# A change to a kernel

A Trainium2 kernel in Tile. Each change is traced through the code before it is run; then its result is given, and at the end why.

## The inputs

From the reference program:

~~~python
D_MODEL = 2048
BATCH = 1
SEQ = 256
DEPTH = 1
D_MIX = D_MODEL
DA_WIDTH = D_MIX // 2
DA_HEADS = 8
DA_HEAD_V = DA_WIDTH // DA_HEADS
DA_HEAD_QK = DA_HEAD_V // 2
GLA_WIDTH = D_MIX - DA_WIDTH
GLA_HEADS = 4
GLA_KEY_DIM = GLA_WIDTH // 2
GLA_HEAD_K = GLA_KEY_DIM // GLA_HEADS
GLA_HEAD_V = GLA_WIDTH // GLA_HEADS
GLA_GATE_RANK = 16
GLA_GATE_NORMALIZER = 16.0
GLA_CHUNK = 64
Q_BLOCK = 128
D_FF = ((8 * D_MODEL // 3 + 255) // 256) * 256
CONV_WIDTH = 3
NORM_EPS = 1e-6
N_MOD = 6
PROJ_SIZES = (DA_WIDTH, DA_WIDTH, DA_WIDTH,
              GLA_KEY_DIM, GLA_KEY_DIM, GLA_WIDTH,
              GLA_WIDTH, GLA_GATE_RANK)
N_PROJ = sum(PROJ_SIZES)
PROJ_SPLITS = tuple(int(s) for s in np.cumsum(PROJ_SIZES)[:-1])
kernel_name = "hybrid_diffattn_gla_convffn_adaln"
_drawn_inputs = setup_inputs
def setup_inputs(seed: int = 0) -> dict:
    key = jax.random.key(seed)
    ks = jax.random.split(key, 20)
    n = jax.random.normal
    f = jnp.float32
    return {
        "x": n(ks[0], (BATCH, SEQ, D_MODEL), f),
        "c": n(ks[1], (BATCH, D_MODEL), f),
        "w_ada": n(ks[2], (DEPTH, D_MODEL, N_MOD * D_MODEL), f) * D_MODEL ** -0.5,
        "b_ada": n(ks[3], (DEPTH, N_MOD * D_MODEL), f) * 0.02,
        "g_mix_norm": 1.0 + 0.02 * n(ks[4], (DEPTH, D_MODEL), f),
        "w_in": n(ks[5], (DEPTH, D_MODEL, N_PROJ), f) * D_MODEL ** -0.5,
        "diff_lambda": 0.1 * n(ks[6], (DEPTH, 4, DA_HEAD_QK), f),
        "g_diff_subln": 1.0 + 0.02 * n(ks[7], (DEPTH, DA_HEAD_V), f),
        "w_gk_up": n(ks[8], (DEPTH, GLA_GATE_RANK, GLA_KEY_DIM), f) * GLA_GATE_RANK ** -0.5,
        "b_gk": 0.02 * n(ks[9], (DEPTH, GLA_KEY_DIM), f),
        "g_gla_norm": 1.0 + 0.02 * n(ks[10], (DEPTH, GLA_HEAD_V), f),
        "w_o": n(ks[11], (DEPTH, D_MIX, D_MODEL), f) * D_MIX ** -0.5,
        "g_ffn_norm": 1.0 + 0.02 * n(ks[12], (DEPTH, D_MODEL), f),
        "w_up": n(ks[13], (DEPTH, D_MODEL, 2 * D_FF), f) * D_MODEL ** -0.5,
        "w_conv": n(ks[14], (DEPTH, CONV_WIDTH, D_FF), f) * CONV_WIDTH ** -0.5,
        "b_conv": 0.02 * n(ks[15], (DEPTH, D_FF), f),
        "w_down": n(ks[16], (DEPTH, D_FF, D_MODEL), f) * D_FF ** -0.5,
        "g_final": 1.0 + 0.02 * n(ks[17], (D_MODEL,), f),
    }
def setup_inputs(seed=0):
    import zlib
    import numpy as np
    out = dict(_drawn_inputs(seed))
    spreads = {}
    factors = {'g_mix_norm': 4.398,
     'g_diff_subln': 62.624,
     'b_gk': 23.42,
     'g_gla_norm': 31.189,
     'g_ffn_norm': 13.275,
     'b_conv': 21.309,
     'g_final': 23.784}
    for name, (base, spread) in spreads.items():
        noise = np.random.default_rng([zlib.crc32(name.encode()), seed]).standard_normal(out[name].shape)
        drawn = base * np.exp(spread * noise) if base else spread * noise
        out[name] = __import__('jax').numpy.asarray(drawn.astype(out[name].dtype))
    for name, factor in factors.items():
        out[name] = (out[name] * factor).astype(out[name].dtype)
    return out
~~~

## The kernel

This version passes the check below. Parts that the changes do not touch are left out, as marked.

~~~python
import math
from contextlib import ExitStack
import concourse.bass as bass
from concourse import mybir
from concourse._compat import with_exitstack
F32 = mybir.dt.float32
F32R = mybir.dt.float32r
BF16 = mybir.dt.bfloat16
U8 = mybir.dt.uint8
AF = mybir.ActivationFunctionType
ALU = mybir.AluOpType
AX = mybir.AxisListType
P = 128
T = 256
NTB = T // P
D = 2048
KT = D // P
KGROUPS = (2, 4, 4, 6)
DA_HEADS = 8
GLA_HEADS = 4
D_FF = 5632
NCH = D_FF // 512
FT = D_FF // P
EPS = 1e-6
DA_SCALE = 64 ** -0.5
GLA_SCALE = 128 ** -0.5
LAM_INIT = 0.8 - 0.6 * math.exp(-0.3 * 0)
NLEV = 7
R_K, R_LAST, R_LATER, R_WO, R_SP, R_UP = 1.2, 0.8, 0.5, 0.5, 1.0, 0.2
F_GLA, F_DA0, F_DA1 = 1.8, 1.5, 1.6
TAIL_O = 0
UGROUPS = (4, 4, 8)
NSP = 7
NK = 9
FIRST_PE = (1, 3, 15)
C_DQ, C_DK, C_DV, C_GQ, C_GK, C_GV, C_GG, C_LOW = 0, 1024, 2048, 3072, 3584, 4096, 5120, 6144
@with_exitstack
def tile_decoder_layer(
    ctx: ExitStack, tc, x, c, w_ada, b_ada, g_mix_norm, w_in, diff_lambda, g_diff_subln,
    w_gk_up, b_gk, g_gla_norm, w_o, g_ffn_norm, w_up, w_conv, b_conv, w_down, g_final, out,
):
    nc = tc.nc
    PSUM = bass.MemoryType.PSUM
    V, A, G, PE = nc.vector, nc.scalar, nc.gpsimd, nc.tensor
    const = ctx.enter_context(tc.tile_pool(name="const", bufs=1))
    xpool = ctx.enter_context(tc.tile_pool(name="xpool", bufs=1))
    accp = ctx.enter_context(tc.tile_pool(name="accp", bufs=2))
    stage = ctx.enter_context(tc.tile_pool(name="stage", bufs=1))
    ktp = ctx.enter_context(tc.tile_pool(name="ktp", bufs=8))
    RAW, WH, WL = 5, 3, 3
# ... lines 51 to 54 left out
    w_down_v = w_down[0].rearrange("(kt p) n -> p kt n", p=P)
    def kt_tile(name):
        return ktp.tile([P, 2, 2, T], F32R, tag="kt", name=name)
    bg, credit, rate = [], [0.0], [0.0]
    fg, fcredit, frate = [], [0.0], [0.0]
    def fstep():
        while fg:
            if next(fg[0], "end") != "end":
                return
            fg.pop(0)
    def fdrain():
        while fg:
            fstep()
    def step():
        while bg:
            if next(bg[0][1], "end") != "end":
                return
            bg.pop(0)
    def drain(name):
        while any(n == name for n, _ in bg):
            step()
    def load_unit(view, kt, c0):
        credit[0] += rate[0]
        while credit[0] >= 1.0:
            credit[0] -= 1.0
            step()
        fcredit[0] = fcredit[0] + frate[0] if fg else 0.0
        while fcredit[0] >= 1.0:
            fcredit[0] -= 1.0
            fstep()
        raw = stage.tile([P, 2, 512], F32, tag="raw", name="raw", bufs=RAW)
        nc.sync.dma_start(out=raw, in_=view[:, kt:kt + 2, c0:c0 + 512])
        h = stage.tile([P, 2, 512], F32R, tag="wh", name="wh", bufs=WH)
        l = stage.tile([P, 2, 512], F32R, tag="wl", name="wl", bufs=WL)
        A.activation(h, raw, AF.Copy)
        V.tensor_tensor(l, raw, h, op=ALU.subtract)
        return h, l
    def b_block(ps, view, c0, kts, xt, first, last, done=None, tail=0):
        units = kts[::2]
        groups = [[kt] for kt in units[:len(units) - tail]] + ([units[-tail:]] if tail else [])
        for gi, group in enumerate(groups):
            ws = [(kt, *load_unit(view, kt, c0)) for kt in group]
            seq = [(kt, h, l, j, m) for kt, h, l in ws for j in range(2) for m in range(4)]
            if len(group) > 1:
                seq.sort(key=lambda x: x[4] // 2)
            for kt, h, l, j, m in seq:
                k = kt + j
                ms = slice(m * P, (m + 1) * P)
                for i, (w, xx) in enumerate(((h, 0), (h, 1), (l, 0))):
                    PE.matmul(
                        ps[:, m * T:(m + 1) * T], w[:, j, ms], xt[k][:, xx, :],
                        start=(first and k == kts[0] and m % 2 == 0 and i == 0),
                        stop=(last and k == kts[-1] and m % 2 == 1 and i == 2),
                        skip_group_check=True,
                    )
                if done and k == kts[-1] and m % 2:
                    done(m - 1)
                    done(m)
    def a_block(ps, view, c0, kts, xt, first, last, tbs=(0, 1)):
        for kt in kts[::2]:
            h, l = load_unit(view, kt, c0)
            for j in range(2):
                k = kt + j
                for tb in tbs:
                    tsl = slice(tb * P, (tb + 1) * P)
                    for i, (w, xx) in enumerate(((h, 0), (l, 0), (h, 1))):
                        PE.matmul(
                            ps[:, tb * 512:(tb + 1) * 512], xt[k][:, xx, tsl], w[:, j, :],
                            start=(first and k == kts[0] and i == 0),
                            stop=(last and k == kts[-1] and i == 2),
                            skip_group_check=True,
                        )
    ident = const.tile([P, P], F32, name="ident")
    G.memset(ident, 0.0)
    G.affine_select(out=ident, in_=ident, compare_op=ALU.not_equal, fill=1.0, base=0,
                    pattern=[[-1, P]], channel_multiplier=1)
    ones = const.tile([P, P], F32, name="ones")
    V.memset(ones, 1.0)
    EPSN = {P: 0, T: 1, D: 2}
    epsn = const.tile([P, 3], F32, name="epsn")
    for n, i in EPSN.items():
        V.memset(epsn[:, i:i + 1], n * EPS)
    def exp_ln_tables():
        tc.keep_in_program_order(A.preload_act_table_set("natural_log_exp_and_others"))
    def rsqrt_m2(dst, src, n, t):
        A.activation(dst, src, AF.Ln, bias=epsn[:, EPSN[n]:EPSN[n] + 1])
        A.activation(dst, dst, AF.Exp, scale=-0.5)
        V.tensor_tensor(t, dst, dst, op=ALU.mult)
        V.scalar_tensor_tensor(t, src, n * EPS, t, op0=ALU.add, op1=ALU.mult)
        V.scalar_tensor_tensor(dst, t, -3.0, dst, op0=ALU.add, op1=ALU.mult)
    vecs = [c[0], g_mix_norm[0], g_ffn_norm[0]]
    cols = const.tile([P, 3 * KT], F32, name="cols")
    bcol = const.tile([P, 6 * KT], F32, name="bcol")
    nconv = const.tile([P, 4, FT], F32, name="nconv")
    xT = xpool.tile([P, KT, T], F32, name="xT")
    s2 = const.tile([P, KT], F32, name="s2")
    sh2 = const.tile([P, KT], F32, name="sh2")
    gt1 = const.tile([P, KT], F32, name="gt1")
    gt2 = const.tile([P, KT], F32, name="gt2")
    w_ada4 = w_ada_v.rearrange("p kt (s n) -> p kt s n", n=D)
    CK, GM, GF = 0, KT, 2 * KT
    def ada_gen(segs, width, c0, finish, psp, on_pe=()):
        n = width * len(segs)
        per = 1024 // n
        acc = accp.tile([P, n], F32, tag="acc", name="acc")
        ps, began = None, False
        n_end = sum(k in on_pe for k in (KT - 2, KT - 1)) // 2 * 2
        if on_pe:
            ps = psp().tile([P, 512], F32, tag="ms", name="ps_mod")
        def columns(src, col):
            for i in range(n // P):
                PE.matmul(ps[:, i:i + 1], src[:, i * P:(i + 1) * P], col, start=(not began and i == 0),
                          stop=False, skip_group_check=True)
        for kt in range(0, KT, per):
            raw = stage.tile([P, per, n], F32, tag="raw", name="raw_a", bufs=RAW)
# ... lines 170 to 185 left out
            if kt + per == KT - n_end or kt + per == KT and not n_end:
                if not on_pe:
                    ps = psp().tile([P, 512], F32, tag="ms", name="ps_mod")
# ... lines 189 to 192 left out
    def mod_cols(s_out, sh_out, seg, g_off, k0, n):
        def finish(ps):
            a, b = k0, k0 + n
            V.tensor_tensor(sh_out[:, a:b], ps[:, 0:n], bcol[:, seg * KT + a:seg * KT + b], op=ALU.add)
            V.tensor_tensor(s_out[:, a:b], ps[:, n:2 * n],
                            bcol[:, (seg + 1) * KT + a:(seg + 1) * KT + b], op=ALU.add)
            V.scalar_tensor_tensor(s_out[:, a:b], s_out[:, a:b], 1.0, cols[:, g_off + a:g_off + b],
                                   op0=ALU.add, op1=ALU.mult)
        return finish
    def gate_cols(dst, seg, hf):
        def finish(ps):
            V.tensor_tensor(dst[:, hf * 8:(hf + 1) * 8], ps[:, 0:8],
                            bcol[:, seg * KT + hf * 8:seg * KT + (hf + 1) * 8], op=ALU.add)
        return finish
    def norm_T(tmp, rst, s_col, sh_col, k0, name, gran):
        res = kt_tile(name)
        val = tmp.tile([P, 2, T], F32, tag="xv", name="xv", bufs=2)
        for j in range(0, 2, gran):
            js = slice(j, j + gran)
            V.tensor_tensor(val[:, js], xT[:, k0 + j:k0 + j + gran],
                            rst.unsqueeze(1).to_broadcast([P, gran, T]), op=ALU.mult)
            for i in range(j, j + gran):
                k = k0 + i
                A.activation(val[:, i], val[:, i], AF.Identity, scale=s_col[:, k:k + 1], bias=sh_col[:, k:k + 1])
            A.activation(res[:, 0, js], val[:, js], AF.Copy)
            V.tensor_tensor(res[:, 1, js], val[:, js], res[:, 0, js], op=ALU.subtract)
        return [res[:, :, i] for i in range(2)]
    p1 = ExitStack()
    c1 = p1.enter_context(tc.tile_pool(name="c1", bufs=1))
    prj = p1.enter_context(tc.tile_pool(name="prj", bufs=1))
    t1 = p1.enter_context(tc.tile_pool(name="t1", bufs=1))
    psm = p1.enter_context(tc.tile_pool(name="psm", bufs=2, space=PSUM))
    pss = p1.enter_context(tc.tile_pool(name="pss", bufs=4, space=PSUM))
    tc.keep_in_program_order(A.preload_act_table_set("silu_and_others"))
    colst = t1.tile([3 * KT, P], F32, tag="w4", name="colst", bufs=3)
    bst = t1.tile([6 * KT, P], F32, tag="w4", name="bst", bufs=3)
    for i, v in enumerate(vecs):
        (nc.sync, nc.scalar, nc.scalar)[i].dma_start(
            out=colst[i * KT:(i + 1) * KT], in_=v.rearrange("(r p) -> r p", p=P))
    nc.scalar.dma_start(out=bst, in_=b_ada[0].rearrange("(r p) -> r p", p=P))
    ps = pss.tile([P, 512], F32, tag="ms", name="ps_cols")
    PE.transpose(ps[:, 0:3 * KT], colst, ident[0:3 * KT, 0:3 * KT])
    V.tensor_copy(cols, ps[:, 0:3 * KT])
    A.activation(cols[:, CK:CK + KT], cols[:, CK:CK + KT], AF.Silu)
    exp_ln_tables()
    V.tensor_scalar(cols[:, GM:GM + 2 * KT], cols[:, GM:GM + 2 * KT], -0.5 * math.sqrt(D), None, op0=ALU.mult)
    ps = pss.tile([P, 512], F32, tag="ms", name="ps_bcol")
    PE.transpose(ps[:, 0:6 * KT], bst, ident[0:6 * KT, 0:6 * KT])
    A.activation(bcol, ps[:, 0:6 * KT], AF.Copy)
    xtok = [[ktp.tile([P, D // 2], F32, tag="kt", name=f"xtok{tb}{hf}") for hf in range(2)] for tb in range(NTB)]
    for tb in range(NTB):
        for hf in range(2):
            nc.scalar.dma_start(out=xtok[tb][hf], in_=x[0, tb * P:(tb + 1) * P, hf * 1024:(hf + 1) * 1024])
    s1 = c1.tile([P, KT], F32, name="s1")
    sh1 = c1.tile([P, KT], F32, name="sh1")
    causal = c1.tile([P, NTB, T], BF16, name="causal")
    wlowh = c1.tile([P, KT, 16], F32R, name="wlowh")
    wlowl = c1.tile([P, KT, 16], F32R, name="wlowl")
    gdiff = c1.tile([P, P], F32, name="gdiff")
    ggla = c1.tile([P, T], F32, name="ggla")
    lam2 = c1.tile([P, 2], F32, name="lam2")
    neglam = c1.tile([P, 1], F32, name="neglam")
    identh = c1.tile([P, DA_HEADS, P], BF16, name="identh")
    cmat = c1.tile([P, NLEV + 2, P], F32R, name="cmat")
    masks = c1.tile([P, NLEV, P], U8, name="masks")
    lowT = c1.tile([32, T], F32, name="lowT")
    def setup_consts():
        dlam = t1.tile([P, 6, 64], F32, tag="w4", name="dlam", bufs=3)
        dl2 = dlam[:, 4:6]
        wlow = t1.tile([P, KT, 16], F32, tag="w4", name="wlow", bufs=3)
        cz = t1.tile([P, NTB, T], F32, tag="w4", name="cz", bufs=3)
        nc.scalar.dma_start(out=wlow, in_=w_in_v[:, :, C_LOW:C_LOW + 16])
        nc.scalar.dma_start(out=gdiff, in_=g_diff_subln[0].partition_broadcast(P))
        nc.scalar.dma_start(out=ggla, in_=g_gla_norm[0].partition_broadcast(P))
        nc.scalar.dma_start(out=dlam[:, 0:4], in_=diff_lambda[0].partition_broadcast(P))
        A.activation(wlowh, wlow, AF.Copy)
        V.tensor_tensor(wlowl, wlow, wlowh, op=ALU.subtract)
        V.tensor_scalar(gdiff, gdiff, -0.5 * (1.0 - LAM_INIT) * math.sqrt(P), None, op0=ALU.mult)
        V.tensor_scalar(ggla, ggla, -0.5 * GLA_SCALE * math.sqrt(T), None, op0=ALU.mult)
        G.memset(lowT, 1.0)
        V.tensor_tensor(dl2, dlam[:, 0:4:2], dlam[:, 1:4:2], op=ALU.mult)
        V.tensor_reduce(lam2, dl2, axis=AX.X, op=ALU.add)
        A.activation(lam2, lam2, AF.Exp)
        V.tensor_tensor(neglam, lam2[:, 1:2], lam2[:, 0:1], op=ALU.subtract)
        V.tensor_scalar(neglam, neglam, -LAM_INIT, None, op0=ALU.add)
        for tb in range(NTB):
            G.iota(cz[:, tb], pattern=[[1, T]], base=-tb * P, channel_multiplier=-1,
                   allow_small_or_imprecise_dtypes=True)
            G.affine_select(out=cz[:, tb], in_=cz[:, tb], compare_op=ALU.is_ge, fill=-1e30,
                            base=tb * P, pattern=[[-1, T]], channel_multiplier=1)
        V.tensor_copy(causal, cz)
        for h in range(DA_HEADS):
            V.tensor_scalar(identh[:, h], ident, 2.0 ** -(h + 1) / DA_SCALE, None, op0=ALU.mult)
        for l in range(NLEV + 2):
            cf = t1.tile([P, P], F32, tag="w4", name="cf", bufs=3)
            G.memset(cf, 1.0)
            if l < NLEV:
                h = 1 << l
                nb = P // (2 * h)
                v = cf.rearrange("p (n two h) -> p n two h", two=2, h=h)
                f, s = v[:, :, 0, :], v[:, :, 1, :]
# ... lines 294 to 308 left out
        for l in range(NLEV):
            h = 1 << l
            nb = P // (2 * h)
            mf = t1.tile([P, P], F32, tag="w4", name="mf", bufs=3)
# ... lines 313 to 315 left out
            G.affine_select(out=s, in_=s, compare_op=ALU.is_ge, fill=0.0, base=0,
                            pattern=[[-2 * h, nb], [0, h]], channel_multiplier=1)
            G.affine_select(out=s, in_=s, compare_op=ALU.is_ge, fill=0.0, base=h - 1,
                            pattern=[[2 * h, nb], [0, h]], channel_multiplier=-1)
            V.tensor_copy(masks[:, l], mf)
    BLOCKS = [
        ("gk", C_GK, True), ("gq", C_GQ, True), ("gv0", C_GV, False), ("gv1", C_GV + 512, False),
        ("gg0", C_GG, False), ("gg1", C_GG + 512, False),
        ("dq0", C_DQ, True), ("dk0", C_DK, True), ("dv0", C_DV, False),
        ("dq1", C_DQ + 512, True), ("dk1", C_DK + 512, True), ("dv1", C_DV + 512, False),
    ]
    BLOCKS, LATER = BLOCKS[:NK], BLOCKS[NK:]
    pj = {n: prj.tile([P, 1024], F32, name=f"pj_{n}") for n, _, _ in BLOCKS}
    def silu_gates():
        for hp in range(2):
            A.activation(pj[f"gg{hp}"], pj[f"gg{hp}"], AF.Silu)
        exp_ln_tables()
        for hp in range(2):
            gv = pj[f"gg{hp}"].rearrange("p (a b) -> p a b", b=T)
            V.tensor_tensor(gv, gv, ggla.unsqueeze(1).to_broadcast([P, 4, T]), op=ALU.mult)
    lsh = c1.tile([P, NTB, 512], F32R, name="lsh")
    lsl = c1.tile([P, NTB, 512], F32R, name="lsl")
    def log_decay():
        wgk = t1.tile([32, 512], F32, tag="w4", name="wgk", bufs=3)
        G.memset(wgk, 0.0)
        nc.scalar.dma_start(out=wgk[0:16], in_=w_gk_up[0])
        nc.scalar.dma_start(out=wgk[16:17], in_=b_gk[0:1, :])
        for tb in range(NTB):
            ps = pss.tile([P, 512], F32, tag="ms", name="ps_z")
            PE.matmul(ps, lowT[:, tb * P:(tb + 1) * P], wgk, start=True, stop=True)
            e = t1.tile([P, 512], F32, tag="w4", name="lse", bufs=3)
            m = t1.tile([P, 512], F32, tag="w4", name="lsm", bufs=3)
            A.activation(e, ps, AF.Abs)
            V.tensor_scalar(m, ps, 0.0, None, op0=ALU.min)
            A.activation(e, e, AF.Exp, scale=-1.0)
            A.activation(e, e, AF.Ln, bias=1.0)
            V.tensor_tensor(m, m, e, op=ALU.subtract)
            A.activation(lsh[:, tb], m, AF.Copy)
            V.tensor_tensor(lsl[:, tb], m, lsh[:, tb], op=ALU.subtract)
    def finish_T(ps, dst, xi):
        n = ps.shape[1] // T
        pv = ps.rearrange("p (n t) -> p n t", t=T)
        A.activation(dst[:, 0, xi:xi + n], pv, AF.Copy)
        V.tensor_tensor(dst[:, 1, xi:xi + n], pv, dst[:, 0, xi:xi + n], op=ALU.subtract)
    Ws, gates_ready = {}, []
    def gla_a(hd):
        hp, hh = hd // 2, hd % 2
        if hd % 2 == 0:
            W = [t1.tile([P, 4, NTB, P], F32, tag=f"W{i}", name=f"W{i}") for i in range(2)]
        else:
            W = [prj.tile([P, 4, NTB, P], F32, tag=f"pj_{n}", name=f"W_{n}") for n in ("dk1", "dv1")]
        hsl = slice(hd * P, (hd + 1) * P)
        for tb in range(NTB):
            for half in range(2):
                ps = pss.tile([P, 512], F32, tag="ms", name="ps_e")
# ... lines 371 to 390 left out
        for tb, src in ((0, kv), (1, qv)):
# ... lines 392 to 394 left out
    def gla_b(hd):
        W = Ws[hd]
# ... lines 397 to 399 left out
        at = t1.tile([P, 3, P], F32, tag="at", name="at", bufs=2)
        a01 = at[:, 0:2]
        for e in range(0, NLEV + 1, 2):
            ps = pss.tile([P, 512], F32, tag="ms", name="ps_a")
# ... lines 404 to 417 left out
        pc = pss.tile([P, 512], F32, tag="ms", name="ps_c")
# ... lines 419 to 421 left out
        po = pss.tile([P, 512], F32, tag="ms", name="ps_o")
# ... lines 423 to 427 left out
        ss, rr, rt = (t1.tile([P, NTB], F32, tag=f"ogs{i}", name=f"ogs{i}", bufs=2) for i in range(3))
        sq = t1.tile([P, T], F32, tag="ogq", name="ogq", bufs=2)
        for tb in range(NTB):
# ... lines 431 to 436 left out
        for tb in range(NTB):
# ... lines 438 to 440 left out
    def gla_T(hd):
        hp, hh = hd // 2, hd % 2
        mixT[4 + hd] = kt_tile(f"mixT{4 + hd}")
        pt = pss.tile([P, 512], F32, tag="ms", name="ps_t")
        for i in range(2):
            for tb in range(NTB):
                c0 = tb * 512 + hh * T + i * P
                PE.transpose(pt[:, i * T + tb * P:i * T + (tb + 1) * P], pj[f"gg{hp}"][:, c0:c0 + P], ident)
        finish_T(pt, mixT[4 + hd], 0)
    da_st = {}
    def da_a(h):
        b, hb = h // 4, h % 4
        q, k = pj[f"dq{b}"], pj[f"dk{b}"]
        st = t1.tile([P, NTB, 8], F32, tag="st", name="st", bufs=3)
        pt = prj.tile([P, NTB, 2, T], F32, tag=("pj_gv0", "pj_gv1")[h % 2], name="pt")
        ps = [pss.tile([P, 512], F32, tag="ms", name=f"ps_s{m}") for m in range(2)]
# ... lines 457 to 475 left out
    def da_b(h):
# ... lines 477 to 479 left out
        pd_ps = pss.tile([P, 512], F32, tag="ms", name="ps_pd")
        V.reciprocal(st[:, :, 4:6], st[:, :, 2:4])
        V.scalar_tensor_tensor(st[:, :, 6:7], st[:, :, 5:6], neglam[:, 0:1], st[:, :, 2:3],
                               op0=ALU.mult, op1=ALU.mult)
        for tb in range(NTB):
            n = (tb + 1) * P
            V.scalar_tensor_tensor(ptile[:, tb, 0, 0:n], ptile[:, tb, 1, 0:n], st[:, tb, 6:7],
                                   ptile[:, tb, 0, 0:n], op0=ALU.mult, op1=ALU.add)
        for i, (tb, kb) in enumerate(((0, 0), (1, 0), (1, 1))):
            PE.transpose(pd_ps[:, i * P:(i + 1) * P], ptile[:, tb, 0, kb * P:(kb + 1) * P], ident)
        pdT = t1.tile([P, 3, P], F32, tag="at", name="pdT", bufs=2)
        A.activation(pdT, pd_ps[:, 0:384].rearrange("p (a b) -> p a b", b=P), AF.Copy)
        yield
        po = pss.tile([P, 512], F32, tag="ms", name="ps_od")
        v0, v1 = (v[:, tb * 512 + hb * P:tb * 512 + (hb + 1) * P] for tb in range(2))
        PE.matmul(po[:, 0:P], pdT[:, 0], v0, start=True, stop=True, skip_group_check=True)
        PE.matmul(po[:, P:2 * P], pdT[:, 1], v0, start=False, stop=False, skip_group_check=True)
        PE.matmul(po[:, P:2 * P], pdT[:, 2], v1, start=False, stop=True, skip_group_check=True)
        yield
        o = pj[f"dq{b}"][:, hb * T:(hb + 1) * T].rearrange("p (t n) -> p t n", t=NTB)
        sq = t1.tile([P, P], F32, tag="odq", name="odq", bufs=1)
        ss, rr, rt = (t1.tile([P, NTB], F32, tag=f"ods{i}", name=f"ods{i}", bufs=2) for i in range(3))
        for tb in range(NTB):
            A.activation(sq, po[:, tb * P:(tb + 1) * P], AF.Square, scale=st[:, tb, 4:5],
                         accum_out=ss[:, tb:tb + 1])
        rsqrt_m2(rr, ss, P, rt)
        V.tensor_tensor(rr, rr, st[:, :, 4], op=ALU.mult)
        for tb in range(NTB):
            V.scalar_tensor_tensor(o[:, tb], po[:, tb * P:(tb + 1) * P], rr[:, tb:tb + 1], gdiff,
                                   op0=ALU.mult, op1=ALU.mult)
        yield
    def da_T(hp):
        b, hb = hp // 2, hp % 2 * 2
        mixT[hp] = kt_tile(f"mixT{hp}")
        pt = pss.tile([P, 512], F32, tag="ms", name="ps_ot")
        for i in range(2):
            for tb in range(NTB):
                c0 = (hb + i) * T + tb * P
                PE.transpose(pt[:, i * T + tb * P:i * T + (tb + 1) * P], pj[f"dq{b}"][:, c0:c0 + P], ident)
        finish_T(pt, mixT[hp], 0)
    psp = [pss]
    def get_ps():
        return psp[0]
    KG = [list(range(sum(KGROUPS[:g]), sum(KGROUPS[:g + 1]))) for g in range(len(KGROUPS))]
    for k0 in range(0, KT, 2):
# ... lines 525 to 532 left out
    def steps(n):
        for _ in range(n):
            step()
    mixT = [None] * (KT // 2)
    def both(*gens):
        gens = list(gens)
        while gens:
            for g in list(gens):
                if next(g, "end") == "end":
                    gens.remove(g)
                else:
                    yield
    def gla():
        for hd in range(GLA_HEADS + 1):
            yield from both(*([gla_b(hd - 1)] if hd else []), *([gla_a(hd)] if hd < GLA_HEADS else []))
    def da(b):
        hs = list(range(4 * b, 4 * b + 4))
        for i in range(5):
            yield from both(*([da_b(hs[i - 1])] if i else []), *([da_a(hs[i])] if i < 4 else []))
            if b and i and i % 2 == 0:
                da_T(hs[i - 1] // 2)
                yield
    hT = []
    def need(kts):
        while len(hT) <= kts[-1]:
            k = len(hT)
            drain(f"ada1_{k}")
            hT.extend(norm_T(t1, rst1, s1, sh1, k, f"hT{k}", 1 if k == 0 else 2))
    def in_block(bi, ps, kts, first, last):
        n, c0, tr = BLOCKS[bi]
        need(kts)
        (b_block if tr else a_block)(ps, w_in_v, c0, kts, hT, first, last)
        if bi != 1:
            return
        if kts[0] == 0:
            setup_consts()
        pl = pss.tile([P, 512], F32, tag="ms", name="ps_low")
        for k in kts:
            for i, (w, xx) in enumerate(((wlowh, 0), (wlowh, 1), (wlowl, 0))):
                PE.matmul(pl[0:16, 0:T], w[:, k, :], hT[k][:, xx, :],
                          start=(k == kts[0] and i == 0), stop=(k == kts[-1] and i == 2))
        if kts[0] == 0:
            A.activation(lowT[0:16], pl[0:16, 0:T], AF.Copy)
        else:
            V.tensor_tensor(lowT[0:16], pl[0:16, 0:T], lowT[0:16], op=ALU.add)
    steps(5)
    rst1 = c1.tile([P, T], F32, name="rst1")
    rst2 = const.tile([P, T], F32, name="rst2")
    ps_r = pss.tile([P, 512], F32, tag="ms", name="ps_r")
    for tb in range(NTB):
        sq = t1.tile([P, D // 2], F32, tag="w4", name="sq", bufs=3)
        sqa = c1.tile([P, 4], F32, name="sqa", bufs=2)
        for hf in range(2):
            tc.keep_in_program_order(
                A.activation(sq, xtok[tb][hf], AF.Square, accum_out=sqa[:, hf:hf + 1]))
        V.tensor_tensor(sqa[:, 0:1], sqa[:, 0:1], sqa[:, 1:2], op=ALU.add)
        rsqrt_m2(sqa[:, 2:3], sqa[:, 0:1], D, sqa[:, 3:4])
        dg = t1.tile([P, P], F32, tag="w4", name="dg", bufs=3)
        V.tensor_scalar(dg, ident, sqa[:, 2:3], None, op0=ALU.mult)
        PE.matmul(ps_r[:, tb * P:(tb + 1) * P], ones, dg, start=True, stop=True)
    A.activation(rst1, ps_r[:, 0:T], AF.Copy)
    for k in range(0, KT, 2):
        ps = pss.tile([P, 512], F32, tag="ms", name="ps_xT")
        for j in range(2):
            for tb in range(NTB):
                PE.transpose(ps[:, j * T + tb * P:j * T + (tb + 1) * P],
                             xtok[tb][k // 8][:, (k % 8 + j) * P:(k % 8 + j + 1) * P], ident)
        A.activation(xT[:, k:k + 2], ps.rearrange("p (a b) -> p a b", b=T), AF.Copy)
    need([1])
    for g, kts in enumerate(KG):
        last = g == len(KG) - 1
        rate[0] = R_LAST if last else R_K
        def open_block(bi):
            ps = psm.tile([P, 1024], F32, tag="mm", name="ps_mm")
            if g:
                A.activation(ps, pj[BLOCKS[bi][0]], AF.Copy)
            return ps
# ... lines 610 to 633 left out
    fg.append(da(0))
    rate[0] = R_LATER
    for n, c0, tr in LATER:
        if n == "dk1":
            while len(fg) > 1:
                fstep()
            frate[0] = F_DA0
        pj[n] = prj.tile([P, 1024], F32, tag=f"pj_{n}", name=f"pj_{n}")
        ps = psm.tile([P, 1024], F32, tag="mm", name="ps_mm")
        (b_block if tr else a_block)(ps, w_in_v, c0, list(range(KT)), hT, True, True)
        A.activation(pj[n], ps, AF.Copy)
    fdrain()
    for hd in range(GLA_HEADS):
# ... lines 647 to 649 left out
    fg.append(da(1))
    frate[0] = F_DA1
    drain("gt1")
    KO = list(range(8, 16)) + list(range(0, 8))
    ps_q = pss.tile([P, 512], F32, tag="ms", name="ps_q")
    def wo_part(nb, ps, a, b):
        mix = [mixT[k // 2][:, :, k % 2] if mixT[k // 2] is not None else None for k in range(KT)]
        def done(m):
            k = nb * 4 + m
            V.scalar_tensor_tensor(xT[:, k], ps[:, m * T:(m + 1) * T], gt1[:, k:k + 1], xT[:, k],
                                   op0=ALU.mult, op1=ALU.add)
            sq = t1.tile([P, T], F32, tag="ogq", name="sq2", bufs=2)
            A.activation(sq, xT[:, k], AF.Square)
            PE.matmul(ps_q[:, 0:T], ones, sq, start=(k == 0), stop=(k == KT - 1))
        b_block(ps, w_o_v, nb * 512, KO[a:b], mix, a == 0, b == KT, done if b == KT else None,
                TAIL_O if nb == 3 else 0)
    rate[0] = R_WO
    po = [psm.tile([P, 1024], F32, tag="mm", name="ps_o") for _ in range(2)]
    for a, b in ((0, 8), (8, 12), (12, 16)):
        if b == KT:
            fdrain()
        for nb in range(2):
            wo_part(nb, po[nb], a, b)
    for j in range(4):
        cst = t1.tile([FT, P], F32, tag="w4", name="cst", bufs=3)
        src = w_conv[0, j] if j < 3 else b_conv[0]
        nc.scalar.dma_start(out=cst, in_=src.rearrange("(r p) -> r p", p=P))
        ps = pss.tile([P, 512], F32, tag="ms", name="ps_cv")
        PE.transpose(ps[:, 0:FT], cst, ident[0:FT, 0:FT])
        A.activation(nconv[:, j], ps[:, 0:FT], AF.Copy)
    for nb in range(2, 4):
        wo_part(nb, psm.tile([P, 1024], F32, tag="mm", name="ps_o"), 0, KT)
    rate[0] = 0.0
    drain("ada2_0")
    rt2 = t1.tile([P, T], F32, tag="ogq", name="rt2", bufs=2)
    rsqrt_m2(rst2, ps_q[:, 0:T], D, rt2)
    h2T = []
    def need2(tmp, kts):
        while len(h2T) <= kts[-1]:
            k = len(h2T)
            drain(f"ada2_{k // 4}")
            h2T.extend(norm_T(tmp, rst2, s2, sh2, k, f"h2T{k}", 1 if k == 0 else 2))
    UG = [list(range(sum(UGROUPS[:g]), sum(UGROUPS[:g + 1]))) for g in range(len(UGROUPS))]
    need2(t1, UG[0])
    p1.close()
    actp = ctx.enter_context(tc.tile_pool(name="actp", bufs=1))
    t2 = ctx.enter_context(tc.tile_pool(name="t2", bufs=1))
    psm = ctx.enter_context(tc.tile_pool(name="psm2", bufs=3, space=PSUM))
    pss = ctx.enter_context(tc.tile_pool(name="pss2", bufs=2, space=PSUM))
    psp[0] = pss
    spill = [actp.tile([P, 2, 1024], F32, tag=f"act{ch}", name=f"spill{ch}") for ch in range(NSP)]
    def up_block(ch, i, g, kts):
        ps = psm.tile([P, 1024], F32, tag="mm", name="ps_h")
        if g:
            A.activation(ps, spill[ch][:, i], AF.Copy)
        b_block(ps, w_up_v, (D_FF, 0)[i] + ch * 512, kts, h2T, g == 0, True)
        return ps
    for g, kts in enumerate(UG[:-1]):
        rate[0] = R_SP
        for ch in range(NSP):
            for i in range(2):
                if ch == NSP - 1 and i == 1:
                    rate[0] = 0.0
                    need2(t2, UG[g + 1])
                A.activation(spill[ch][:, i], up_block(ch, i, g, kts), AF.Copy)
    act = []
    rate[0] = R_UP
    for ch in range(NCH):
        first, kts = (len(UG) - 1, UG[-1]) if ch < NSP else (0, list(range(KT)))
        gv = up_block(ch, 0, first, kts).rearrange("p (m t) -> p m t", t=T)
        y = t2.tile([P, 4, T], F32, tag="w4", name="y", bufs=3)
        for m in range(4):
            f = ch * 4 + m
            A.activation(y[:, m], gv[:, m], AF.Identity, scale=nconv[:, 2, f:f + 1], bias=nconv[:, 3, f:f + 1])
            for s in (1, 2):
                V.scalar_tensor_tensor(y[:, m, s:T], gv[:, m, 0:T - s], nconv[:, 2 - s, f:f + 1], y[:, m, s:T],
                                       op0=ALU.mult, op1=ALU.add)
        A.activation(y, y, AF.Gelu)
        uv = up_block(ch, 1, first, kts).rearrange("p (m t) -> p m t", t=T)
        V.tensor_tensor(y, uv, y, op=ALU.mult)
        a = actp.tile([P, 2, 4, T], F32R, tag=f"act{ch}", name=f"act{ch}")
        A.activation(a[:, 0], y, AF.Copy)
        V.tensor_tensor(a[:, 1], y, a[:, 0], op=ALU.subtract)
        act += [a[:, :, m] for m in range(4)]
    gfin = [ktp.tile([P, D // 2], F32, tag="kt", name=f"gfin{hf}") for hf in range(2)]
    for hf in range(2):
        nc.scalar.dma_start(out=gfin[hf], in_=g_final[hf * 1024:(hf + 1) * 1024].partition_broadcast(P))
        A.activation(gfin[hf], gfin[hf], AF.Copy, scale=-0.5 * math.sqrt(D))
    z = [[ktp.tile([P, D // 2], F32, tag="kt", name=f"z{tb}{hf}") for hf in range(2)] for tb in range(NTB)]
    exp_ln_tables()
    ssq3 = const.tile([P, NTB, 4], F32, name="ssq3")
    ss3, rst3, rt3 = (const.tile([P, NTB], F32, name=n) for n in ("ss3", "rst3", "rt3"))
    KD = list(range(FT))
    for nb in range(4):
        ps = psm.tile([P, 1024], F32, tag="mm", name="ps_d")
        b_block(ps, w_down_v, nb * 512, KD, act, True, True)
        if nb == 0:
            rate[0] = 0.0
            drain("gt2")
        csl = slice(nb % 2 * 512, (nb % 2 + 1) * 512)
        for m in range(4):
            k = nb * 4 + m
            V.scalar_tensor_tensor(xT[:, k], ps[:, m * T:(m + 1) * T], gt2[:, k:k + 1], xT[:, k],
                                   op0=ALU.mult, op1=ALU.add)
        for tb in range(NTB):
            pt = pss.tile([P, 512], F32, tag="ms", name="ps_y")
            for m in range(4):
                PE.transpose(pt[:, m * P:(m + 1) * P], xT[:, nb * 4 + m, tb * P:(tb + 1) * P], ident)
            sq = t2.tile([P, 512], F32, tag="xv", name="sq3", bufs=2)
            A.activation(sq, pt, AF.Square, accum_out=ssq3[:, tb, nb:nb + 1])
            V.tensor_tensor(z[tb][nb // 2][:, csl], pt, gfin[nb // 2][:, csl], op=ALU.mult)
    for tb in range(NTB):
        V.tensor_reduce(ss3[:, tb:tb + 1], ssq3[:, tb], axis=AX.X, op=ALU.add)
        rsqrt_m2(rst3[:, tb:tb + 1], ss3[:, tb:tb + 1], D, rt3[:, tb:tb + 1])
        for hf in range(2):
            hs = slice(hf * 1024, (hf + 1) * 1024)
            zz = z[tb][hf]
            if hf == 0:
                V.tensor_scalar(zz, zz, rst3[:, tb:tb + 1], None, op0=ALU.mult)
            else:
                A.activation(zz, zz, AF.Copy, scale=rst3[:, tb:tb + 1])
            (nc.sync, nc.scalar)[hf].dma_start(out=out[0, tb * P:(tb + 1) * P, hs], in_=zz)
_INS = ['x', 'c', 'w_ada', 'b_ada', 'g_mix_norm', 'w_in', 'diff_lambda', 'g_diff_subln', 'w_gk_up', 'b_gk',
        'g_gla_norm', 'w_o', 'g_ffn_norm', 'w_up', 'w_conv', 'b_conv', 'w_down', 'g_final']
_OUTS = [((1, 256, 2048), 'float32')]
def kernel(**inputs):
# ... lines 776 to 779 left out
    from concourse.bass_utils import run_bass_kernel_spmd as _run
    nc = _bacc.Bacc("TRN2", target_bir_lowering=False, num_devices=1)
    arrays, args = {}, []
    for name in _INS:
        a = _np.ascontiguousarray(inputs[name])
        arrays[f"in_{name}_dram"] = a
        args.append(nc.dram_tensor(f"in_{name}_dram", a.shape, _mybir.dt.from_np(a.dtype), kind="ExternalInput").ap())
    for i, (shape, dtype) in enumerate(_OUTS):
        dt = _mybir.dt.from_np(_np.dtype(dtype))
        args.append(nc.dram_tensor(f"out_{i}_dram", shape, dt, kind="ExternalOutput").ap())
# ... lines 790 to 795 left out
~~~

## The check

Each version is built for the chip and then run in the instruction-level simulator with its race detector on. The run must end, and the outputs must be finite and agree with the reference within bounds. A version can fail by a data race, a semaphore race, a deadlock, NaN or inf, wrong values, a read of memory that it has not written, or a refusal by the build. The simulator fills memory that was never written with NaN and refuses most reads of bytes that still belong to an earlier tile. Tile gives a tile its slot at its first write; tiles of one tag take their slots in the order in which the code first writes them, while other ready work may be reordered; a deadlock over slots is found when the kernel is built.

## Change 1, to the kernel above

~~~diff
--- before.py
+++ after.py
@@ -29,6 +29,7 @@
 R_K, R_LAST, R_LATER, R_WO, R_SP, R_UP = 1.2, 0.8, 0.5, 0.5, 1.0, 0.2
 F_GLA, F_DA0, F_DA1 = 1.8, 1.5, 1.6
 TAIL_O = 0
+TAIL_D = 2
 UGROUPS = (4, 4, 8)
 NSP = 7
 NK = 9
@@ -91,6 +92,7 @@
         return h, l
     def b_block(ps, view, c0, kts, xt, first, last, done=None, tail=0):
         units = kts[::2]
+        rest = None
         groups = [[kt] for kt in units[:len(units) - tail]] + ([units[-tail:]] if tail else [])
         for gi, group in enumerate(groups):
             ws = [(kt, *load_unit(view, kt, c0)) for kt in group]
@@ -107,9 +109,18 @@
                         stop=(last and k == kts[-1] and m % 2 == 1 and i == 2),
                         skip_group_check=True,
                     )
+                if rest:
+                    rest = (rest[0] - 1, rest[1])
+                    if rest[0] == 0:
+                        rest[1]()
+                        rest = None
                 if done and k == kts[-1] and m % 2:
                     done(m - 1)
-                    done(m)
+                    rest = (4, done(m))
+                    if not rest[1]:
+                        rest = None
+            if rest and group is groups[-1]:
+                rest[1]()
     def a_block(ps, view, c0, kts, xt, first, last, tbs=(0, 1)):
         for kt in kts[::2]:
             h, l = load_unit(view, kt, c0)
@@ -213,8 +224,12 @@
                             rst.unsqueeze(1).to_broadcast([P, gran, T]), op=ALU.mult)
             for i in range(j, j + gran):
                 k = k0 + i
+                if gran == 1:
+                    A.activation(res[:, 0, i], val[:, i], AF.Identity, scale=s_col[:, k:k + 1],
+                                 bias=sh_col[:, k:k + 1])
                 A.activation(val[:, i], val[:, i], AF.Identity, scale=s_col[:, k:k + 1], bias=sh_col[:, k:k + 1])
-            A.activation(res[:, 0, js], val[:, js], AF.Copy)
+            if gran > 1:
+                A.activation(res[:, 0, js], val[:, js], AF.Copy)
             V.tensor_tensor(res[:, 1, js], val[:, js], res[:, 0, js], op=ALU.subtract)
         return [res[:, :, i] for i in range(2)]
     p1 = ExitStack()
@@ -246,8 +261,7 @@
     s1 = c1.tile([P, KT], F32, name="s1")
     sh1 = c1.tile([P, KT], F32, name="sh1")
     causal = c1.tile([P, NTB, T], BF16, name="causal")
-    wlowh = c1.tile([P, KT, 16], F32R, name="wlowh")
-    wlowl = c1.tile([P, KT, 16], F32R, name="wlowl")
+    wlow2 = c1.tile([P, KT, 32], F32R, name="wlow2")
     gdiff = c1.tile([P, P], F32, name="gdiff")
     ggla = c1.tile([P, T], F32, name="ggla")
     lam2 = c1.tile([P, 2], F32, name="lam2")
@@ -255,7 +269,7 @@
     identh = c1.tile([P, DA_HEADS, P], BF16, name="identh")
     cmat = c1.tile([P, NLEV + 2, P], F32R, name="cmat")
     masks = c1.tile([P, NLEV, P], U8, name="masks")
-    lowT = c1.tile([32, T], F32, name="lowT")
+    lowT = c1.tile([64, T], F32, name="lowT")
     def setup_consts():
         dlam = t1.tile([P, 6, 64], F32, tag="w4", name="dlam", bufs=3)
         dl2 = dlam[:, 4:6]
@@ -265,8 +279,8 @@
         nc.scalar.dma_start(out=gdiff, in_=g_diff_subln[0].partition_broadcast(P))
         nc.scalar.dma_start(out=ggla, in_=g_gla_norm[0].partition_broadcast(P))
         nc.scalar.dma_start(out=dlam[:, 0:4], in_=diff_lambda[0].partition_broadcast(P))
-        A.activation(wlowh, wlow, AF.Copy)
-        V.tensor_tensor(wlowl, wlow, wlowh, op=ALU.subtract)
+        A.activation(wlow2[:, :, 0:16], wlow, AF.Copy)
+        V.tensor_tensor(wlow2[:, :, 16:32], wlow, wlow2[:, :, 0:16], op=ALU.subtract)
         V.tensor_scalar(gdiff, gdiff, -0.5 * (1.0 - LAM_INIT) * math.sqrt(P), None, op0=ALU.mult)
         V.tensor_scalar(ggla, ggla, -0.5 * GLA_SCALE * math.sqrt(T), None, op0=ALU.mult)
         G.memset(lowT, 1.0)
@@ -336,10 +350,11 @@
     lsh = c1.tile([P, NTB, 512], F32R, name="lsh")
     lsl = c1.tile([P, NTB, 512], F32R, name="lsl")
     def log_decay():
-        wgk = t1.tile([32, 512], F32, tag="w4", name="wgk", bufs=3)
+        wgk = t1.tile([64, 512], F32, tag="w4", name="wgk", bufs=3)
         G.memset(wgk, 0.0)
-        nc.scalar.dma_start(out=wgk[0:16], in_=w_gk_up[0])
-        nc.scalar.dma_start(out=wgk[16:17], in_=b_gk[0:1, :])
+        for i in range(2):
+            nc.scalar.dma_start(out=wgk[16 * i:16 * i + 16], in_=w_gk_up[0])
+        nc.scalar.dma_start(out=wgk[32:33], in_=b_gk[0:1, :])
         for tb in range(NTB):
             ps = pss.tile([P, 512], F32, tag="ms", name="ps_z")
             PE.matmul(ps, lowT[:, tb * P:(tb + 1) * P], wgk, start=True, stop=True)
@@ -497,7 +512,7 @@
         PE.matmul(po[:, P:2 * P], pdT[:, 2], v1, start=False, stop=True, skip_group_check=True)
         yield
         o = pj[f"dq{b}"][:, hb * T:(hb + 1) * T].rearrange("p (t n) -> p t n", t=NTB)
-        sq = t1.tile([P, P], F32, tag="odq", name="odq", bufs=1)
+        sq = t1.tile([P, P], F32, tag="odr", name="odq", bufs=1)
         ss, rr, rt = (t1.tile([P, NTB], F32, tag=f"ods{i}", name=f"ods{i}", bufs=2) for i in range(3))
         for tb in range(NTB):
             A.activation(sq, po[:, tb * P:(tb + 1) * P], AF.Square, scale=st[:, tb, 4:5],
@@ -568,13 +583,13 @@
             setup_consts()
         pl = pss.tile([P, 512], F32, tag="ms", name="ps_low")
         for k in kts:
-            for i, (w, xx) in enumerate(((wlowh, 0), (wlowh, 1), (wlowl, 0))):
-                PE.matmul(pl[0:16, 0:T], w[:, k, :], hT[k][:, xx, :],
-                          start=(k == kts[0] and i == 0), stop=(k == kts[-1] and i == 2))
+            for xx in range(2):
+                PE.matmul(pl[0:32, 0:T], wlow2[:, k, :], hT[k][:, xx, :],
+                          start=(k == kts[0] and xx == 0), stop=(k == kts[-1] and xx == 1))
         if kts[0] == 0:
-            A.activation(lowT[0:16], pl[0:16, 0:T], AF.Copy)
+            A.activation(lowT[0:32], pl[0:32, 0:T], AF.Copy)
         else:
-            V.tensor_tensor(lowT[0:16], pl[0:16, 0:T], lowT[0:16], op=ALU.add)
+            V.tensor_tensor(lowT[0:32], pl[0:32, 0:T], lowT[0:32], op=ALU.add)
     steps(5)
     rst1 = c1.tile([P, T], F32, name="rst1")
     rst2 = const.tile([P, T], F32, name="rst2")
@@ -651,6 +666,7 @@
     frate[0] = F_DA1
     drain("gt1")
     KO = list(range(8, 16)) + list(range(0, 8))
+    sqs = t1.tile([P, T], F32, tag="odq", name="sqs", bufs=1)
     ps_q = pss.tile([P, 512], F32, tag="ms", name="ps_q")
     def wo_part(nb, ps, a, b):
         mix = [mixT[k // 2][:, :, k % 2] if mixT[k // 2] is not None else None for k in range(KT)]
@@ -658,9 +674,17 @@
             k = nb * 4 + m
             V.scalar_tensor_tensor(xT[:, k], ps[:, m * T:(m + 1) * T], gt1[:, k:k + 1], xT[:, k],
                                    op0=ALU.mult, op1=ALU.add)
+            if k == 0:
+                A.activation(sqs, xT[:, k], AF.Square)
+                return
             sq = t1.tile([P, T], F32, tag="ogq", name="sq2", bufs=2)
             A.activation(sq, xT[:, k], AF.Square)
-            PE.matmul(ps_q[:, 0:T], ones, sq, start=(k == 0), stop=(k == KT - 1))
+            if k < KT - 2:
+                V.tensor_tensor(sqs, sq, sqs, op=ALU.add)
+            if k == KT - 3:
+                PE.matmul(ps_q[:, 0:T], ones, sqs, start=True, stop=False)
+            if k >= KT - 2:
+                PE.matmul(ps_q[:, 0:T], ones, sq, start=False, stop=(k == KT - 1))
         b_block(ps, w_o_v, nb * 512, KO[a:b], mix, a == 0, b == KT, done if b == KT else None,
                 TAIL_O if nb == 3 else 0)
     rate[0] = R_WO
@@ -731,36 +755,49 @@
         A.activation(a[:, 0], y, AF.Copy)
         V.tensor_tensor(a[:, 1], y, a[:, 0], op=ALU.subtract)
         act += [a[:, :, m] for m in range(4)]
+    exp_ln_tables()
     gfin = [ktp.tile([P, D // 2], F32, tag="kt", name=f"gfin{hf}") for hf in range(2)]
     for hf in range(2):
         nc.scalar.dma_start(out=gfin[hf], in_=g_final[hf * 1024:(hf + 1) * 1024].partition_broadcast(P))
         A.activation(gfin[hf], gfin[hf], AF.Copy, scale=-0.5 * math.sqrt(D))
     z = [[ktp.tile([P, D // 2], F32, tag="kt", name=f"z{tb}{hf}") for hf in range(2)] for tb in range(NTB)]
-    exp_ln_tables()
-    ssq3 = const.tile([P, NTB, 4], F32, name="ssq3")
+    ssq3 = const.tile([P, NTB, 8], F32, name="ssq3")
     ss3, rst3, rt3 = (const.tile([P, NTB], F32, name=n) for n in ("ss3", "rst3", "rt3"))
     KD = list(range(FT))
     for nb in range(4):
         ps = psm.tile([P, 1024], F32, tag="mm", name="ps_d")
-        b_block(ps, w_down_v, nb * 512, KD, act, True, True)
+        def done(m, nb=nb, ps=ps):
+            k = nb * 4 + m
+            V.scalar_tensor_tensor(xT[:, k], ps[:, m * T:(m + 1) * T], gt2[:, k:k + 1], xT[:, k],
+                                   op0=ALU.mult, op1=ALU.add)
+            if m % 2 == 0:
+                return
+            def back():
+                c0 = (k - 1) % 8 * P
+                for tb in range(NTB):
+                    pt = pss.tile([P, 512], F32, tag="ms", name="ps_y")
+                    for j in range(2):
+                        PE.transpose(pt[:, j * P:(j + 1) * P], xT[:, k - 1 + j, tb * P:(tb + 1) * P], ident)
+                    sq = t2.tile([P, T], F32, tag="xv", name="sq3", bufs=2)
+                    def square():
+                        A.activation(sq, pt[:, 0:T], AF.Square, accum_out=ssq3[:, tb, k // 2:k // 2 + 1])
+                    def scale():
+                        V.tensor_tensor(z[tb][nb // 2][:, c0:c0 + T], pt[:, 0:T],
+                                        gfin[nb // 2][:, c0:c0 + T], op=ALU.mult)
+                    for f in ((square, scale), (scale, square))[tb]:
+                        f()
+            return back
+        b_block(ps, w_down_v, nb * 512, KD, act, True, True, done if nb else None, TAIL_D if nb == 3 else 0)
         if nb == 0:
             rate[0] = 0.0
             drain("gt2")
-        csl = slice(nb % 2 * 512, (nb % 2 + 1) * 512)
-        for m in range(4):
-            k = nb * 4 + m
-            V.scalar_tensor_tensor(xT[:, k], ps[:, m * T:(m + 1) * T], gt2[:, k:k + 1], xT[:, k],
-                                   op0=ALU.mult, op1=ALU.add)
-        for tb in range(NTB):
-            pt = pss.tile([P, 512], F32, tag="ms", name="ps_y")
             for m in range(4):
-                PE.transpose(pt[:, m * P:(m + 1) * P], xT[:, nb * 4 + m, tb * P:(tb + 1) * P], ident)
-            sq = t2.tile([P, 512], F32, tag="xv", name="sq3", bufs=2)
-            A.activation(sq, pt, AF.Square, accum_out=ssq3[:, tb, nb:nb + 1])
-            V.tensor_tensor(z[tb][nb // 2][:, csl], pt, gfin[nb // 2][:, csl], op=ALU.mult)
+                back = done(m)
+                if m % 2:
+                    back()
+    V.tensor_reduce(ss3, ssq3, axis=AX.X, op=ALU.add)
+    rsqrt_m2(rst3, ss3, D, rt3)
     for tb in range(NTB):
-        V.tensor_reduce(ss3[:, tb:tb + 1], ssq3[:, tb], axis=AX.X, op=ALU.add)
-        rsqrt_m2(rst3[:, tb:tb + 1], ss3[:, tb:tb + 1], D, rt3[:, tb:tb + 1])
         for hf in range(2):
             hs = slice(hf * 1024, (hf + 1) * 1024)
             zz = z[tb][hf]
~~~

### Trace

1. The diff, in its order.
 - Constants: `TAIL_D = 2`.
 - `b_block`: a variable `rest` holds a counter and a deferred callback, the return value of `done(m)`.
 - `norm_T`: with `gran == 1`, `res[:, 0, i]` comes straight from an Identity activation.
 - `wlowh`/`wlowl` merge into `wlow2` [P, KT, 32]; `lowT` becomes [64, T].
 - `log_decay`: `wgk` becomes [64, 512], with the weight rows loaded twice and the bias in row 32.
 - `da_b`: tag `odq` becomes `odr`.
 - `in_block`: two matmuls per k into `pl[0:32]`.
 - `wo_part`: `sqs` (tag `odq`) accumulates squares; `ps_q` takes three matmuls.
 - Tail: `exp_ln_tables()` moves earlier, `ssq3` becomes [P, NTB, 8], `done`/`back` replace the per-nb evacuation, and the final reduce covers both token blocks.

2. `norm_T`, `gran == 1`. The new activation reads `val[:, i]` before the in-place Identity overwrites it, so both see the same input. `res[:, 0, i]` is then the F32R form of the affine result, and the subtract uses the fp32 `val`. Each half of `res` is written before its read. With `gran == 2` the Copy remains. Closed.

3. `wlow2`. Columns 0:16 are written by the activation and 16:32 by the subtract, which reads 0:16. Each matmul has a stationary operand of 32 columns and writes `pl[0:32, 0:T]`. Rows 0:16 hold high·x and rows 16:32 hold low·x, for both parts of x. The start flag is on the first k with `xx == 0`, the stop flag on the last k with `xx == 1`. Partitions 0 to 31 are one quadrant, and every row is active. Closed.

4. `lowT` and `wgk`. `G.memset(lowT, 1.0)` fills 64 rows, then rows 0:32 are replaced for the first group and added to later. `wgk` is zeroed on 64 rows, then rows 0:16 and 16:32 each get `w_gk_up`, and row 32 gets `b_gk`. The product is (high + low)·w + 1·b, and rows 33 to 63 give 1·0. The row count of 64 matches on both operands. Closed.

5. Tags `odr` and `odq`. Does `sqs` share a slot with the square scratch of `da_b`? That scratch now uses `odr`, and `odq` belongs to `sqs` alone. Per partition, `odq` grows from 512 to 1024 bytes and `odr` adds 512, so growth is 1 KiB. The total cannot be formed from the printed lines; the growth is small.

6. `wo_part`. At k = 0 `sqs` is written and `done` returns. At k = 1..13 `sq` is added to `sqs`. At k = 13 (`KT - 3`) the add precedes the matmul with `start=True`. k = 14 and 15 add their own `sq`, the last with `stop`. Sixteen squares are counted once each. These callbacks return None, so `rest = (4, None)` is reset at once by `if not rest[1]`. Closed.

7. `b_block` in the down projection with a tail, nb = 3. There are 22 units; the last group is units 40 and 42, sorted by `m // 2`. Two units need two `wh` and two `wl` slots out of three each, so slots suffice. The first half has 8 items, ending with k = 43, m = 1. There `done(0)` and `done(1)` run and `rest = (4, back)`. The second half has 8 items: after four, `rest[0] == 0` and `back` runs. At k = 43, m = 3 a new `rest` is set, and `if rest and group is groups[-1]` runs it. Both pairs are evacuated.

8. `b_block` with no tail, nb = 1 and nb = 2. The call passes `done if nb else None` and tail 0. The last group is the single unit 42, and its sequence runs j = 0, m = 0..3, then j = 1, m = 0..3. The counter test sits at the level of the `for i` loop, so it counts once per (j, m) item, not once per matmul.
 - j = 1, m = 1: `done(0)`, `done(1)`, `rest = (4, back)` for the first pair.
 - j = 1, m = 2: the counter becomes 3.
 - j = 1, m = 3: the counter becomes 2, not 0. Then `m % 2` is true again, and `rest = (4, done(m))` replaces the tuple.
 Does any line call the first `back` before the replacement? `rest[1]()` occurs only at counter zero and after the last group; by then `rest` names the second pair's callback. The first pair's callback is lost.

9. What is lost. `done` itself ran for all four m, so `xT` is updated. For nb = 1 the lost `back` has k = 5: it would write `ssq3[:, tb, 2:3]` and `z[tb][0][:, 512:768]` for both tb. For nb = 2 it has k = 9: `ssq3[:, tb, 4:5]` and `z[tb][1][:, 0:256]`. For nb = 0 the loop after `drain("gt2")` calls `back()` for both odd m, and nb = 3 is complete by step 7. So columns 0, 1, 3, 5, 6, 7 of `ssq3` are written, and 2 and 4 never are: no memset of `ssq3` is printed, and its name is new at this place.

10. The readers. `V.tensor_reduce(ss3, ssq3, axis=AX.X, op=ALU.add)` reads all eight columns, the two unwritten ones included. `ssq3` lies in the `const` pool, opened first and never closed, so these bytes were never written and hold the NaN fill. The sum makes `ss3` NaN, then `rst3`. The scaling of `zz` next reads all 1024 columns of each `z` tile, of which 256 were never written under that name. `z` uses tag `kt`, whose slots carried earlier tiles, so that read meets another tile's bytes.

11. Remaining places. `exp_ln_tables()` now precedes the Copy activations of `gfin`, after the last Gelu in the code. `gfin` and `z` need six `kt` slots of eight, once `h2T` is no longer read. In `back`, `square` and `scale` are called inside the same loop trip, so the closures see the right `pt`, `sq` and `tb`. One VectorE input is PSUM (`pt`), within what the Trainium skill allows on its PSUM page. `ss3` is [P, 2] from [P, 2, 8], matching. No further fault closes here.

12. Weighing. The lost callback follows from Python control flow at build time, so it holds on every schedule. The first event is the final reduce reading two never-written columns of `ssq3`, followed by reads of unwritten `z` columns over older tiles. The forecast is a read of memory that was never written; NaN on the way is the nearest alternative label for the same fault.

Verdict before the run: it reads memory that it has not written, or goes out of bounds (chance of passing: 3 in 100).

### Result

The version read memory that it had not written, or went out of bounds.

~~~text
RuntimeError: Attempt to read data for sbuf tensor ssq3_11308 (id: 1374) accessed memory that's partially uninitialized
~~~

## Trying a fix

Steps 8 to 10 found this: the refused read of `ssq3` meets columns 2 and 4, lost when `b_block` replaces a pending `rest`. The repair must run every callback once. Running it before replacement also keeps the count of 4 that the tail uses.

~~~diff
--- before.py
+++ after.py
@@ -116,4 +116,6 @@
                         rest = None
                 if done and k == kts[-1] and m % 2:
+                    if rest:
+                        rest[1]()
                     done(m - 1)
                     rest = (4, done(m))
~~~

For nb = 1 and 2 the first pair's `back` now runs at m = 3, before the second pair's `done`, so all eight `ssq3` columns and all `z` columns are written. The tail of nb = 3 and `wo_part`, whose callbacks return None, are unchanged. No tile grows; four more short-lived `ps_y` tiles take their turns in two slots. A wrong value that the refused read hid is the remaining risk, and it looks small. Chance of passing: 92 in 100.

The patched version passed the check.

The run confirms that every deferred `back` needed by the final reads now runs; the patched version was not run on a chip. The patch cures the fault and keeps the change. What it gives up is the planned distance of four items: for nb = 1 and nb = 2 the first pair's callback runs after two. The printed code shows no other place that needs mending.

## Why change 1 failed

The rule, from the check and the message, is that most reads of never-written bytes are refused, the reduce's read of `ssq3` here among them. A single pending slot must therefore be run before it is assigned again. Before the change these lines had no such slot: each trip of the `nb` loop wrote its own column of `ssq3` and its 512 columns of `z` directly. A chip would be harmed: two of eight partial sums of squares would be leftover bytes, and 256 columns in each `z` tile would never be computed.

The trace in hindsight. The forecast was right, by the real cause. Step 8 decided it, counting 4, 3, 2 before the overwrite; steps 9 and 10 name the lost columns and the reader, and they recount correctly.

Step 9: "its name is new at this place" holds for the order of the kernel, where the tile is made here and no earlier line writes it. It would be false of the change, since `ssq3` already stood in the passing kernel, as [P, NTB, 4]. Step 10: "The sum makes `ss3` NaN" did not happen in this run, because the simulator refused the read itself.

The second fault of step 10, unwritten `z` columns, has the same lost callback as its cause, and the patched version does not have it. Step 5 left the space total open because of left-out lines; the failing version's run got past the build, so that total was no obstacle.

To carry over. When work is deferred into a single pending slot with a countdown, count the items between two assignments in every caller's loop shape (here with and without the tail) and check that the slot is run before it is overwritten.
